# A change to a kernel

A Trainium2 kernel in Tile. Each change is traced through the code before it is run; then its result is given, and at the end why.

## The inputs

From the reference program:

~~~python
D_MODEL = 1024
BATCH = 1
SEQ = 256
DEPTH = 2
HEAD_DIM = 64
SB_HEADS = 8
MOBA_HEADS = 8
SB_WIDTH = SB_HEADS * HEAD_DIM
MOBA_WIDTH = MOBA_HEADS * HEAD_DIM
SB_Q_BLOCK = 128
MOBA_BLOCK = 256
MOBA_TOPK = 3
MOBA_Q_CHUNK = 128
ROPE_THETA = 500000.0
ROPE_DIM = HEAD_DIM // 4
D_FF = -(-8 * D_MODEL // (3 * 256)) * 256
DEEPNORM_ALPHA = (2 * DEPTH) ** 0.25
DEEPNORM_BETA = (8 * DEPTH) ** -0.25
LN_EPS = 1e-5
IN_COLS = 3 * SB_WIDTH + 3 * MOBA_WIDTH + 2 * D_MODEL
kernel_name = "hybrid_stickbreaking_moba_swiglu_deepnorm"
_drawn_inputs = setup_inputs
def setup_inputs(seed: int = 0) -> dict:
    key = jax.random.key(seed)
    ks = jax.random.split(key, 12)
    nrm = lambda k, shape, s: jax.random.normal(k, shape, jnp.float32) * s
    L = DEPTH
    return {
        "x": jax.random.normal(ks[0], (BATCH, SEQ, D_MODEL), jnp.float32),
        "w_in": nrm(ks[1], (L, D_MODEL, IN_COLS), D_MODEL ** -0.5),
        "w_branch_sb": nrm(ks[2], (L, SB_WIDTH, D_MODEL), SB_WIDTH ** -0.5),
        "w_branch_moba": nrm(ks[3], (L, MOBA_WIDTH, D_MODEL), MOBA_WIDTH ** -0.5),
        "w_out": nrm(ks[4], (L, D_MODEL, D_MODEL), D_MODEL ** -0.5 * DEEPNORM_BETA),
        "ln_mix_g": 1.0 + nrm(ks[5], (L, D_MODEL), 0.02),
        "ln_mix_b": nrm(ks[6], (L, D_MODEL), 0.02),
        "w_ffn_gate": nrm(ks[7], (L, D_MODEL, D_FF), D_MODEL ** -0.5),
        "w_ffn_up": nrm(ks[8], (L, D_MODEL, D_FF), D_MODEL ** -0.5),
        "w_ffn_down": nrm(ks[9], (L, D_FF, D_MODEL), D_FF ** -0.5 * DEEPNORM_BETA),
        "ln_ffn_g": 1.0 + nrm(ks[10], (L, D_MODEL), 0.02),
        "ln_ffn_b": nrm(ks[11], (L, D_MODEL), 0.02),
    }
def setup_inputs(seed=0):
    import zlib
    import numpy as np
    out = dict(_drawn_inputs(seed))
    spreads = {}
    factors = {}
    for name, (base, spread) in spreads.items():
        noise = np.random.default_rng([zlib.crc32(name.encode()), seed]).standard_normal(out[name].shape)
        drawn = base * np.exp(spread * noise) if base else spread * noise
        out[name] = __import__('jax').numpy.asarray(drawn.astype(out[name].dtype))
    for name, factor in factors.items():
        out[name] = (out[name] * factor).astype(out[name].dtype)
    return out
~~~

## The kernel

This version passes the check below.

~~~python
from contextlib import ExitStack
import concourse.bass as bass
import concourse.tile as tile
from concourse import mybir
from concourse._compat import with_exitstack
F32 = mybir.dt.float32
F32R = mybir.dt.float32r
AF = mybir.ActivationFunctionType
OP = mybir.AluOpType
AX = mybir.AxisListType
PSUM = bass.MemoryType.PSUM
P = 128
DEPTH = 2
D = 1024
S = 256
KC = D // P
DH = 64
WIDTH = 512
NPAIR = 4
D_FF = 2816
NFC = D_FF // P
ROPE = 16
THETA = 500000.0
ALPHA = (2 * DEPTH) ** 0.25
EPS = 1e-5
NEG = -1e30
GCOLS = 1024
NG_LAYER = 122
EARLY = [*range(8), 8, 14, 9, 15, 20, 24, 21, 25, *range(10, 14), *range(16, 20), 22, 23, *range(26, 40)]
NACT = 12
NWIDE = 4
NTOK_FC = 4
class Weave:
    def __init__(self):
        self.t = self.act_t = self.dve_t = self.pool_t = 0.0
        self.sides = []
        self.busy = False
    def act(self, e, n, f, *args, **kw):
        f(*args, **kw)
        self.act_t = max(self.act_t, e) + n / 1200.0 + ACT_FIXED
        return self.act_t + HOP
    def dve(self, e, n, f, *args, **kw):
        f(*args, **kw)
        self.dve_t = max(self.dve_t, e) + n / 960.0 + DVE_FIXED
        return self.dve_t + HOP
    def pool(self, e, f, *args, **kw):
        f(*args, **kw)
        self.pool_t = max(self.pool_t, e) + 0.3
        return self.pool_t + HOP
    def add(self, gen, due=0.0, last=False):
        side = [gen, due]
        self.sides.insert(len(self.sides) if last or not self.sides else len(self.sides) - 1, side)
        return side
    def _step(self, side):
        self.busy = True
        try:
            side[1] = next(side[0])
        except StopIteration:
            self.sides.remove(side)
        self.busy = False
    def tick(self):
        if self.busy:
            return
        for side in list(self.sides):
            while side in self.sides and side[1] <= self.t:
                self._step(side)
    def start(self, gen):
        side = self.add(gen)
        if not self.busy:
            self._step(side)
        return side
    def finish(self, sides):
        left = [s for s in sides if s in self.sides]
        while left:
            side = min(left, key=lambda s: s[1])
            self._step(side)
            left = [s for s in left if s in self.sides]
class WeightStream:
    def __init__(self, nc, pool, w, total, weave, rings):
        self.nc, self.pool, self.w, self.total, self.weave = nc, pool, w, total, weave
        self.loaded, self.split = 0, NWHOLE
        self.done = -1
        self.current = 0
        self.rings = rings
        self._lay()
        self.dma_t = 1.7
        self.raw, self.parts, self.there, self.ready = {}, {}, {}, {}
    def _lay(self):
        self.place, self.after, there, c = [], [], [], 0
        for g in range(self.total):
            c += (shift(g % NG_LAYER) - c) % LINES
            if c + GCOLS > RING:
                c = shift(g % NG_LAYER)
            hit = [m for m, b in there if b < c + GCOLS and c < b + GCOLS]
            there = [(m, b) for m, b in there if m not in hit] + [(g, c)]
            self.place.append(c)
            self.after.append(max(hit, default=-1))
            c += GCOLS
    def _pieces(self, g):
        n = 2 if g < 4 else 1
        c = GCOLS // n
        return [slice(i * c, (i + 1) * c) for i in range(n)]
    def load(self, upto, between=lambda g, i: None):
        while self.loaded < min(upto, self.total):
            g = self.loaded
            t = self.pool.tile([P, GCOLS], F32, tag="raw", name=f"raw{g}", bufs=NRAW)
            for i, sl in enumerate(self._pieces(g)):
                self.nc.sync.dma_start(t[:, sl], self.w[place(g), :, sl])
                between(g, i)
            self.raw[g] = t
            self.dma_t = max(self.dma_t, self.ready.get(g - NRAW, 0.0) + 0.5) + 1.46
            self.there[g] = self.dma_t + 1.0
            self.loaded += 1
    def line(self):
        nc, weave = self.nc, self.weave
        while self.split < self.total:
            g = self.split
            ahead = g - self.current
            if self.after[g] > self.done:
                yield weave.t + 0.1
                continue
            if ahead >= LEAD and max(weave.dve_t, weave.act_t) > weave.t + BACKLOG:
                yield weave.t + 0.2
                continue
            self.load(g + NRAW)
            if ahead > 0:
                yield self.there[g]
            hi, lo = (ring[:, self.place[g]:self.place[g] + GCOLS] for ring in self.rings)
            t = self.raw.pop(g)
            n = GCOLS // len(self._pieces(g))
            for sl in self._pieces(g):
                e = weave.act(self.there[g], n, nc.scalar.copy, hi[:, sl], t[:, sl])
            if g - self.current > 0:
                yield e
            for sl in self._pieces(g):
                e = weave.dve(e, n, nc.vector.tensor_sub, lo[:, sl], t[:, sl], hi[:, sl].bitcast(F32))
            self.parts[g], self.ready[g] = (hi, lo), e
            self.split += 1
            self.load(g + 1 + NRAW)
    def used(self, g):
        self.done = max(self.done, g)
    def take(self, g):
        self.current = max(self.current, g)
        while self.split <= g:
            self.weave._step(self.side)
        self.weave.t = max(self.weave.t, self.ready[g])
        return self.parts[g]
LINES = 64
RING = 10 * GCOLS + LINES
NRAW = 6
NWHOLE = 2
X_AFTER = {(0, 1): ((1, 0), (0, 1)), (1, 1): ((1, 1), (0, 2)), (2, 1): ((1, 2),)}
NSPLIT = 10
HOLD = 8
N_WARM = 6
LEAD = 2
BACKLOG = 0.37
HOP = 0.21
ACT_FIXED = 0.08
DVE_FIXED = 0.06
MARGIN = 0.29
def place(g):
    l, r = divmod(g, NG_LAYER)
    return l * NG_LAYER + (EARLY[r] if r < len(EARLY) else r)
def shift(r):
    if 8 <= r < 16 or 24 <= r < 48 or 64 <= r < 100:
        return 16
    return 0
@with_exitstack
def hybrid_trunk_kernel(ctx: ExitStack, tc: tile.TileContext, w, xT_in, x_in, ln_in,
                        ident_in, mask_in, rope_in, out):
    nc = tc.nc
    big = ctx.enter_context(tc.tile_pool(name="big", bufs=1))
    wpool = ctx.enter_context(tc.tile_pool(name="wpool", bufs=1))
    acts = ctx.enter_context(tc.tile_pool(name="acts", bufs=NACT))
    const = ctx.enter_context(tc.tile_pool(name="const", bufs=1))
    work = ctx.enter_context(tc.tile_pool(name="work", bufs=1))
    small = ctx.enter_context(tc.tile_pool(name="small", bufs=2))
    psM = ctx.enter_context(tc.tile_pool(name="psM", bufs=2, space=PSUM))
    psC = ctx.enter_context(tc.tile_pool(name="psC", bufs=2, space=PSUM))
    psB = ctx.enter_context(tc.tile_pool(name="psB", bufs=2, space=PSUM))
    ctx.enter_context(tc.manual_schedule())
    def unit(name, shape, dt=F32):
        return acts.tile(shape, dt, tag="u4", name=name)
    def pair_tiles(name, shape):
        return tuple(unit(f"{name}_{n}", shape, F32R) for n in ("hi", "lo"))
    def small_work(name, shape):
        return work.tile(shape, F32, tag="T", name=name, bufs=3)
    def wide_work(name, dt=F32):
        return work.tile([P, 2, 384], dt, tag="A", name=name, bufs=NWIDE)
    def bankM(name, shape):
        return psM.tile(shape, F32, tag="M", name=name)
    def bankC(name, shape):
        return psC.tile(shape, F32, tag="C", name=name)
    taken = [False]
    def banksB(name):
        return psB.tile([P, 2, 512], F32, tag="B", name=name)
    def turnB():
        while taken[0]:
            yield weave.t + 0.1
        taken[0] = True
    few = big.tile([P, 32], F32, name="few")
    zero, mhalf = few[:, 0:1], few[:, 1:2]
    xT_hi = big.tile([P, KC, S], F32R, name="xT_hi")
    xT_lo = big.tile([P, KC, S], F32R, name="xT_lo")
    xs = [big.tile([P, D], F32, name=f"x{t}") for t in range(2)]
    whi = big.tile([P, RING], F32R, name="whi")
    rope = big.tile([P, 2, 2, ROPE], F32, name="rope")
    wlo = big.tile([P, RING], F32R, name="wlo")
    weave = Weave()
    ws = WeightStream(nc, wpool, w, DEPTH * NG_LAYER, weave, (whi, wlo))
    act, dve, pool = weave.act, weave.dve, weave.pool
    xT_raw = [unit(f"xT_raw{t}", [P, KC, P]) for t in range(2)]
    ident = const.tile([P, P], F32, name="ident")
    ends = const.tile([P, 384], F32, name="ends")
    mask = const.tile([P, 2, P], F32, name="mask")
    warm = small.tile([P, 1], F32, tag="nmu", name="warm")
    nc.gpsimd.memset(ends, 0.0)
    nc.gpsimd.memset(ends[:, P - 1::2 * P], 1.0)
    nc.vector.memset(zero, 0.0)
    nc.vector.memset(mhalf, -0.5)
    nc.scalar.activation(warm, zero, AF.Sigmoid)
    idle = unit("idle", [P, 512], F32R)
    nc.vector.memset(idle.bitcast(F32), 0.0)
    busy = bankC("busy", [P, 512])
    for i in range(N_WARM):
        nc.tensor.matmul(busy, idle[:, :P], idle, start=True, stop=True)
    def load_xT(t, ks):
        nc.sync.dma_start(xT_raw[t][:, ks, :], xT_in[:, t, ks, :])
    def split_xT(t, ks):
        n = (ks.stop - ks.start) * P
        hi = xT_hi[:, ks, t * P:(t + 1) * P]
        e = act(ws.dma_t, n, nc.scalar.copy, hi, xT_raw[t][:, ks, :])
        dve(e, n, nc.vector.tensor_sub, xT_lo[:, ks, t * P:(t + 1) * P], xT_raw[t][:, ks, :], hi.bitcast(F32))
    kcs = [slice(0, 2), slice(2, 4), slice(4, 8)]
    ws.side = weave.add(ws.line(), last=True)
    load_xT(0, kcs[0])
    def between(g, i):
        for t, k in X_AFTER.get((g, i), ()):
            load_xT(t, kcs[k])
    ws.load(4, between)
    for k in range(2):
        for t in range(2):
            split_xT(t, kcs[k])
    for k in range(4, KC, 2):
        split_xT(0, slice(k, k + 2))
        ws.take(k // 2)
        split_xT(1, slice(k, k + 2))
    weave.t = 4.5
    def late_loads():
        nc.sync.dma_start(ident, ident_in)
        nc.sync.dma_start(rope, rope_in)
        nc.sync.dma_start(mask, mask_in)
        yield 60.0
        for t in range(2):
            nc.sync.dma_start(xs[t], x_in[t * P:(t + 1) * P, :])
    weave.add(late_loads(), 12.0)
    def mm(o, a, b, start, stop):
        nc.tensor.matmul(o, a, b, start=start, stop=stop)
        n = 1
        for d in b.shape[1:]:
            n *= d
        weave.t += (max(n, 256) / 2400.0 + 0.002) * a.shape[0] / P
    def mm3(o, s_hi, s_lo, m_hi, m_lo, start, stop):
        mm(o, s_hi, m_hi, start, False)
        mm(o, s_hi, m_lo, False, False)
        mm(o, s_lo, m_hi, False, stop)
        weave.tick()
    def transpose(o, a):
        nc.tensor.transpose(o, a, ident)
        weave.t += 0.11
    def pe_after(e):
        weave.t = max(weave.t, e)
    def pe_done():
        return weave.t + HOP
    def split_line(hi, lo, src, n, e):
        e = act(e, n, nc.scalar.copy, hi, src)
        yield e
        return dve(e, n, nc.vector.tensor_sub, lo, src, hi.bitcast(F32))
    def split_to(hi, lo, src, n):
        return weave.start(split_line(hi, lo, src, n, pe_done()))
    def whole(o, g, t, first):
        raw = ws.raw[g].rearrange("p (k c) -> p k c", k=2)
        for k in range(2):
            nc.tensor.matmul(o, xT_raw[t][:, 2 * g + k, :], raw[:, k, :], start=first and k == 0, stop=False)
            weave.t += 4 * WIDTH / 2400.0
            weave.tick()
    def tok_major(o, g, t, first, last, k0):
        if g < NWHOLE:
            return whole(o, g, t, first)
        hi, lo = ws.take(g)
        hi = hi.rearrange("p (k c) -> p k c", k=2)
        lo = lo.rearrange("p (k c) -> p k c", k=2)
        for k in range(2):
            ts = slice(t * P, (t + 1) * P)
            mm3(o, xT_hi[:, k0 + k, ts], xT_lo[:, k0 + k, ts], hi[:, k, :], lo[:, k, :],
                first and k == 0, last and k == 1)
    def both_tokens(name, g0, put):
        acc = [banksB(f"{name}{t}")[:, 0, :] if g0 == 4 else bankM(f"{name}{t}", [P, WIDTH]) for t in range(2)]
        order = ((0, 0), (1, 0), (0, 1), (1, 1), (0, 2), (1, 2), (0, 3)) if g0 <= 4 else \
            ((0, 0), (0, 1), (0, 2), (1, 0), (1, 1), (0, 3), (1, 2))
        for t, k in order + ((1, 3),):
            tok_major(acc[t], g0 + k, t, k == 0, k == 3, 2 * k)
            if t == 1:
                ws.used(g0 + k)
            if k == 3:
                put(t, acc[t])
    def feat_major(o, g):
        hi, lo = ws.take(g)
        hi = hi.rearrange("p (k c) -> p k c", k=KC)
        lo = lo.rearrange("p (k c) -> p k c", k=KC)
        for k in range(KC):
            mm3(o, hi[:, k, :], lo[:, k, :], xT_hi[:, k, :], xT_lo[:, k, :], k == 0, k == KC - 1)
        ws.used(g)
    def token_out(o, g, t, s_hi, s_lo, first, last):
        hi, lo = ws.take(g)
        ts = slice(t * P, (t + 1) * P)
        for c0, ps in o:
            cs = slice(c0, c0 + ps.shape[-1])
            mm3(ps, s_hi[:, ts], s_lo[:, ts], hi[:, cs], lo[:, cs], first, last)
    ROWS = [slice(h * DH, (h + 1) * DH) for h in range(2)]
    def scaled_line(hi, lo, src, n, c, e):
        e = act(e, n, nc.scalar.activation, hi, src, AF.Copy, scale=c)
        yield e
        return dve(e, n, nc.vector.scalar_tensor_tensor, lo, src, c, hi.bitcast(F32), op0=OP.mult, op1=OP.subtract)
    def rope_line(name, ps, t, put):
        tmp = small_work(f"{name}_tok{t}", [P, 8, DH])
        e = act(pe_done(), WIDTH, nc.scalar.copy, tmp, ps.rearrange("p (h d) -> p h d", d=DH))
        yield e
        half = ROPE // 2
        a = small.tile([P, 8, ROPE], F32, tag="ra", name=f"{name}_ra{t}", bufs=1)
        b = small.tile([P, 8, ROPE], F32, tag="rb", name=f"{name}_rb{t}", bufs=1)
        cc = rope[:, t, 0, None, :].to_broadcast([P, 8, ROPE])
        s0 = rope[:, t, 1, None, :half].to_broadcast([P, 8, half])
        s1 = rope[:, t, 1, None, half:].to_broadcast([P, 8, half])
        mul = nc.vector.tensor_mul
        dve(e, P, mul, a, tmp[:, :, :ROPE], cc)
        dve(e, P // 2, mul, b[:, :, :half], tmp[:, :, half:ROPE], s0)
        dve(e, P // 2, mul, b[:, :, half:], tmp[:, :, :half], s1)
        e = dve(e, 2 * P, nc.vector.tensor_add, tmp[:, :, :ROPE], a, b)
        yield e + MARGIN
        tp = bankC(f"{name}_tp{t}", [P, NPAIR, P])
        flat = tmp.rearrange("p h d -> p (h d)")
        pe_after(e)
        for p in range(NPAIR):
            transpose(tp[:, p, :], flat[:, p * P:(p + 1) * P])
        yield pe_done()
        yield from put(tp, slice(t * P, (t + 1) * P), pe_done())
    PARTS = ((0, P), (P, 384))
    def scores(name, q, k, m, p0):
        ss = [banksB(f"{name}_s{j}") for j in range(2)]
        for j, s in enumerate(ss):
            for qs, ks in ((slice(0, P), slice(0, P)), (slice(P, S), slice(0, S))):
                for n, (a, b) in enumerate(((0, 0), (0, 1), (1, 0))):
                    for h, r in enumerate(ROWS):
                        mm(s[:, h, qs.start:qs.start + ks.stop], q[a][r, p0 + j, qs], k[b][r, p0 + j, ks],
                           n == 0, n == 2)
        e = pe_done()
        yield e
        ends_ = []
        for s in ss:
            diag = s.rearrange("p h (a c) -> p h a c", c=256)[:, :, :, :P]
            ends_.append(dve(e, 512, nc.vector.tensor_add, diag, diag,
                             mask[:, m, None, None, :].to_broadcast([P, 2, 2, P])))
        return ss, ends_
    def weighted(name, d, wts, v, oT, es, due=None):
        yield max(es) + MARGIN
        pTs = [banksB(f"{name}_pT{j}") for j in range(2)]
        pe_after(max(es))
        for pT, wt in zip(pTs, wts):
            for h in range(2):
                for c in range(3):
                    cs = slice(c * P, (c + 1) * P)
                    transpose(pT[:, h, cs], wt[:, h, cs])
        e = pe_done()
        yield e
        for j in range(2):
            parts = [wide_work(f"{name}_p{n}{j}", F32R) for n in ("hi", "lo")]
            e = yield from split_line(*parts, pTs[j][:, :, :384], 768, e)
            if j == 1:
                taken[0] = False
            weave.start(product_line(f"{name}_o{j}", 2 * d + j, parts, v, oT, e, due))
    def product_line(name, p, parts, v, oT, e, due):
        yield e + MARGIN
        while due is not None and len(due) < 2:
            yield weave.t + 0.1
        pe_after(e)
        o = bankC(name, [P, 2, S])
        for h in range(2):
            va, vb = (x[:, 2 * p + h].rearrange("p a c -> p (a c)") for x in v)
            for n, part in enumerate(parts):
                mm(o[:, h, :], va, part[:, h, :S], h == n == 0, False)
            for n, part in enumerate(parts):
                mm(o[:, h, P:], vb, part[:, h, S:], False, h == n == 1)
        e = pe_done()
        yield e
        if not oT:
            oT.extend(pair_tiles(name[:4] + "o", [P, NPAIR, S]))
        low = small_work(f"{name}_low", [P, 2, S])
        both = small_work(f"{name}_both", [P, S])
        e = act(e, 2 * S, nc.scalar.copy, low[:DH], o[DH:])
        yield e
        for h, r in enumerate(ROWS):
            e = dve(e, S, nc.vector.tensor_add, both[r], o[:DH, h, :], low[:DH, h, :])
        yield e
        yield from split_line(oT[0][:, p, :], oT[1][:, p, :], both, S, e)
    def sb_line(name, d, q, q_there, ps, v, oT, done):
        k = work.tile([P, 2, 2, S], F32R, tag="sbk", name=f"{name}k")
        k = [k[:, n] for n in range(2)]
        e = yield from split_line(*k, ps, WIDTH, pe_done())
        e = max(e, q_there[0])
        yield e + MARGIN
        yield from turnB()
        pe_after(e)
        ss, es = yield from scores(name, q, k, 0, 0)
        ws_, fs = [], []
        for s, e in zip(ss, es):
            yield e
            keep, beta = (wide_work(f"{name}_{n}{len(ws_)}") for n in ("keep", "beta"))
            e1 = act(e, 768, nc.scalar.activation, keep, s[:, :, :384], AF.Sigmoid, scale=-1.0)
            e2 = act(e, 768, nc.scalar.activation, beta, s[:, :, :384], AF.Sigmoid)
            e1 = weave.pool(e1, nc.gpsimd.memset, keep[:, :, P - 1::2 * P], 0.0)
            ws_.append((keep, beta))
            fs.append((e1, e2))
        done.append(name)
        es = []
        for (keep, beta), (e1, e2) in zip(ws_, fs):
            yield e1
            for h in range(2):
                back = keep[:, h, ::-1]
                dve(e1, 2 * 384, nc.vector.tensor_tensor_scan, back, back, ends[:, ::-1], 1.0, OP.mult, OP.add)
            w, nxt = (x.rearrange("p h c -> p (h c)") for x in (beta, keep))
            es.append(dve(e2, 768, nc.vector.tensor_mul, w[:, :767], w[:, :767], nxt[:, 1:]))
        yield from weighted(name, d, [beta for _, beta in ws_], v, oT, es)
    def mb_line(name, d, q, k, v, oT, before, done, scored):
        while len(before) < 2:
            yield weave.t + 0.1
        while len(scored) < d:
            yield weave.t + 0.1
        yield from turnB()
        scored.append(name)
        ss, es = yield from scores(name, q, k, 1, 2 * d)
        work_, fs = [], []
        for s, e in zip(ss, es):
            nmax = small.tile([P, 2, 2], F32, tag="nmax", name=f"{name}_nmax{len(fs)}")
            for n, (a, b) in enumerate(PARTS):
                e = dve(e, 2 * (b - a), nc.vector.tensor_reduce, nmax[:, :, n], s[:, :, a:b],
                        axis=AX.X, op=OP.max, negate=True)
            work_.append((s, nmax))
            fs.append(e)
        exs, es = [], []
        for (s, nmax), e in zip(work_, fs):
            yield e
            ssum = small.tile([P, 2, 2], F32, tag="ssum", name=f"{name}_ssum{len(es)}")
            ex = wide_work(f"{name}_e{len(es)}")
            for h in range(2):
                for n, (a, b) in enumerate(PARTS):
                    e = act(e, b - a + 300, nc.scalar.activation, ex[:, h, a:b], s[:, h, a:b], AF.Exp,
                            bias=nmax[:, h, n:n + 1], accum_out=ssum[:, h, n:n + 1])
            exs.append((ex, ssum))
            es.append(e)
        done.append(name)
        fs = []
        for (ex, ssum), e in zip(exs, es):
            yield e
            rec = small.tile([P, 2, 2], F32, tag="rec", name=f"{name}_rec{len(fs)}")
            e = dve(e, 32, nc.vector.reciprocal, rec, ssum)
            for n, (a, b) in enumerate(PARTS):
                e = dve(e, 2 * (b - a), nc.vector.tensor_mul, ex[:, :, a:b], ex[:, :, a:b],
                        rec[:, :, n:n + 1].to_broadcast([P, 2, b - a]))
            fs.append(e)
        yield from weighted(name, d, [ex for ex, _ in exs], v, oT, fs, scored)
    halves = [slice(h * 512, (h + 1) * 512) for h in range(2)]
    def residual(e, x, cs, ps, sum_out=None):
        return dve(e, cs.stop - cs.start, nc.vector.scalar_tensor_tensor, x[:, cs], x[:, cs], ALPHA, ps,
                   op0=OP.mult, op1=OP.add, accum_out=sum_out)
    def scale_shift(e, x, cols, sub, op, scale, g, b, e_scale):
        for c in cols:
            dve(e, c.stop - c.start, nc.vector.scalar_tensor_tensor, x[:, c], x[:, c], sub, g[:, c],
                op0=op, op1=OP.mult)
        for c in cols:
            e = dve(e_scale, c.stop - c.start, nc.vector.scalar_tensor_tensor, x[:, c], x[:, c], scale,
                    b[:, c], op0=OP.mult, op1=OP.add)
            yield c, e
    def norm_line(name, t, junk, gb):
        x = xs[t]
        st = small.tile([P, 2], F32, tag="st", name=f"{name}_st{t}")
        nmu = small.tile([P, 1], F32, tag="nmu", name=f"{name}_nmu{t}")
        ve = small.tile([P, 1], F32, tag="ve", name=f"{name}_ve{t}")
        e = pe_done()
        for h in range(2):
            e = residual(e, x, halves[h], junk[:, h, :], st[:, h:h + 1])
        e = dve(e, 16, nc.vector.tensor_scalar, nmu, st[:, 0:1], st[:, 1:2], -1.0 / D, op0=OP.add, op1=OP.mult)
        e2 = act(e, D + 100, nc.scalar.activation, junk, x.rearrange("p (h c) -> p h c", h=2), AF.Square,
                 bias=nmu, accum_out=ve)
        e2 = pool(e2, nc.gpsimd.tensor_scalar, ve, ve, 1.0 / D, EPS, op0=OP.mult, op1=OP.add)
        e2 = pool(e2, nc.gpsimd.tensor_tensor, ve, ve, mhalf, op=OP.pow)
        ends = [e for _, e in scale_shift(e, x, halves, nmu, OP.add, ve, *gb, e2)]
        for h in range(2):
            yield ends[h] + MARGIN
            tp = bankC(f"{name}_tp{t}{h}", [P, 4, P])
            pe_after(ends[h])
            for j in range(4):
                transpose(tp[:, j, :], x[:, (4 * h + j) * P:(4 * h + j + 1) * P])
            ks = slice(h * 4, (h + 1) * 4)
            ts = slice(t * P, (t + 1) * P)
            e = pe_done()
            yield e
            xT_ready[t] = yield from split_line(xT_hi[:, ks, ts], xT_lo[:, ks, ts], tp, 512, e)
    xT_ready = [0.0, 0.0]
    def last_norm(name, t, banks, gb, down):
        x = xs[t]
        st = small.tile([P, 3, 6], F32, tag="bn", name=f"{name}_bn{t}", bufs=1)
        mv = small.tile([P, 2], F32, tag="mv", name=f"{name}_mv{t}", bufs=1)
        ve = small.tile([P, 1], F32, tag="ve", name=f"{name}_ve{t}")
        cols = [slice(c0, c0 + ps.shape[-1]) for c0, ps in banks]
        if t == 0:
            down(banks)
        for i, (c0, ps) in enumerate(banks):
            if t == 1:
                down([(c0, ps)])
            residual(pe_done(), x, cols[i], ps)
            e = dve(0.0, cols[i].stop - c0, nc.vector.bn_stats, st[:, i, :], x[:, cols[i]])
        e = dve(e, 16, nc.vector.bn_aggr, mv, st[:, :len(banks), :])
        e2 = pool(e, nc.gpsimd.tensor_scalar, ve, mv[:, 1:2], EPS, None, op0=OP.add)
        e2 = pool(e2, nc.gpsimd.tensor_tensor, ve, ve, mhalf, op=OP.pow)
        for c, _ in scale_shift(e, x, cols, mv[:, 0:1], OP.subtract, ve, *gb, e2):
            nc.sync.dma_start(out[t * P:(t + 1) * P, c], x[:, c])
    def v_parts(name):
        return [unit(f"{name}{t}", [P, 2 * NPAIR, 2, DH], F32R) for t in range(2)]
    def split_v(v, ps):
        split_to(v[:, :, 0, :], v[:, :, 1, :], ps.rearrange("p (h c) -> p h c", c=DH), WIDTH)
    def load_gb(l, i):
        tiles = []
        for j in range(2):
            a = unit(f"ln{l}{i}{j}", [P, D])
            nc.sync.dma_start(a, ln_in[4 * l + 2 * i + j].partition_broadcast(P))
            tiles.append(a)
        return tiles
    norms = []
    for l in range(DEPTH):
        G = l * NG_LAYER
        L = f"l{l}"
        v_sb = v_parts(L + "vsb")
        q_mb = pair_tiles(f"{L}qmb", [P, NPAIR, S])
        def put_qmb(tp, ts, e):
            return scaled_line(*(q[:, :, ts] for q in q_mb), tp, WIDTH, 0.125, e)
        ropes = []
        def put_v(t, ps):
            split_v(v_sb[t], ps)
        def put_q(t, ps):
            ropes.append(weave.start(rope_line(L + "qmb", ps, t, put_qmb)))
        if l == 0:
            both_tokens(f"{L}pv", G, put_v)
            both_tokens(f"{L}pq", G + 4, put_q)
        else:
            for t in range(2):
                weave.finish(norms[:t + 1])
                pe_after(xT_ready[t])
                for j, put in enumerate((put_v, put_q)):
                    ps = bankM(f"{L}pvq{j}{t}", [P, WIDTH])
                    for i in range(4):
                        g = G + 4 * j + i
                        tok_major(ps, g, t, i == 0, i == 3, 2 * i)
                        if t == 1:
                            ws.used(g)
                    put(t, ps)
        sides, sigmoids, exps, gates, waiting = [], [], [], [], []
        o_sb, o_mb, scored = [], [], []
        def sb_pairs(d, g):
            q = work.tile([P, 2, 2, S], F32R, tag="sbq", name=f"{L}sbq{d}")
            q, there = [q[:, n] for n in range(2)], [0.0]
            def q_line(ps):
                there[0] = 1e9
                there[0] = yield from scaled_line(*q, ps, WIDTH, 0.125, pe_done())
            for n, name in enumerate("qk"):
                ps = bankM(f"{L}p{name}{d}", [P, 2, S])
                for j in range(2):
                    feat_major(ps[:, j, :], g + 2 * n + j)
                if n == 0:
                    first = weave.start(q_line(ps))
            weave.finish([first])
            sides.append(weave.start(sb_line(f"{L}sb{d}", d, q, there, ps, v_sb, o_sb, sigmoids)))
        def gate(c, g):
            if c % 2 == 0:
                gates.append(unit(f"{L}gate{c // 2}", [P, 2, 2, S]))
            ps = bankM(f"{L}pg{c}", [P, 2, S])
            for b in range(2):
                feat_major(ps[:, b, :], g + b)
            dst = gates[c // 2][:, c % 2]
            if len(exps) == 2:
                act(pe_done(), 512, nc.scalar.activation, dst, ps, AF.Sigmoid)
            else:
                act(pe_done(), 512, nc.scalar.copy, dst, ps)
                waiting.append(dst)
        sb_pairs(0, G + 8)
        sb_pairs(1, G + 12)
        k_mb = pair_tiles(f"{L}kmb", [P, NPAIR, S])
        def put_kmb(tp, ts, e):
            return split_line(*(k[:, :, ts] for k in k_mb), tp, WIDTH, e)
        both_tokens(f"{L}pk", G + 16, lambda t, ps: ropes.append(weave.start(rope_line(L + "kmb", ps, t, put_kmb))))
        v_mb = v_parts(L + "vmb")
        both_tokens(f"{L}pu", G + 20, lambda t, ps: split_v(v_mb[t], ps))
        gate(0, G + 24)
        weave.finish(ropes)
        for d in range(2):
            sides.append(weave.add(mb_line(f"{L}mb{d}", d, q_mb, k_mb, v_mb, o_mb, sigmoids, exps, scored)))
        for c in range(1, KC):
            gate(c, G + 24 + 2 * c)
        weave.finish(sides)
        for dst in waiting:
            act(0.0, 512, nc.scalar.activation, dst, dst, AF.Sigmoid)
        gb = load_gb(l, 0)
        m_t = [pair_tiles(f"{L}m{i}", [P, 4, S]) for i in range(2)]
        def m_parts(c):
            return m_t[c // 4][0][:, c % 4, :], m_t[c // 4][1][:, c % 4, :]
        for c in range(KC):
            g = G + 40 + c
            hi, lo = ws.take(g)
            hi = hi.rearrange("p (b k n) -> p b k n", b=2, k=4)
            lo = lo.rearrange("p (b k n) -> p b k n", b=2, k=4)
            ps = bankM(f"{L}pb{c}", [P, 2, S])
            for b, o in enumerate((o_sb, o_mb)):
                for k in range(4):
                    mm3(ps[:, b, :], hi[:, b, k, :], lo[:, b, k, :],
                        o[0][:, k, :], o[1][:, k, :], k == 0, k == 3)
            ws.used(g)
            mt = small_work(f"{L}mt{c}", [P, 2, S])
            dve(pe_done(), 512, nc.vector.tensor_mul, mt, gates[c // 2][:, c % 2], ps)
            e = dve(0.0, S, nc.vector.tensor_add, mt[:, 0, :], mt[:, 0, :], mt[:, 1, :])
            weave.add(split_line(*m_parts(c), mt[:, 0, :], S, e), e)
        norms = []
        for t in range(2):
            acc = banksB(f"{L}pw{t}")
            for c in range(KC):
                token_out([(512 * h, acc[:, h, :]) for h in range(2)], G + 48 + c, t, *m_parts(c), c == 0, c == KC - 1)
                if t == 1:
                    ws.used(G + 48 + c)
            norms.append(weave.start(norm_line(f"{L}a", t, acc, gb)))
        h_t = [pair_tiles(f"{L}h{i}", [P, 4, S]) for i in range((NFC + 3) // 4)]
        def h_parts(c):
            return h_t[c // 4][0][:, c % 4, :], h_t[c // 4][1][:, c % 4, :]
        def h_line(name, ps, j, t):
            sg = small_work(name, [P, 256])
            e = act(pe_done(), 256, nc.scalar.activation, sg, ps[:, :256], AF.Sigmoid)
            yield e
            dve(e, 256, nc.vector.tensor_mul, sg, sg, ps[:, :256])
            e = dve(e, 256, nc.vector.tensor_mul, sg, sg, ps[:, 256:])
            yield e + MARGIN
            tp = bankC(name + "T", [P, 2, P])
            pe_after(e)
            for i in range(2):
                transpose(tp[:, i, :], sg[:, i * P:(i + 1) * P])
            ts = slice(t * P, (t + 1) * P)
            e = pe_done()
            yield e
            yield from split_line(h_t[0][0][:, 2 * j:2 * j + 2, ts], h_t[0][1][:, 2 * j:2 * j + 2, ts], tp, 256, e)
        def swiglu_line(name, ps, hi, lo):
            sg = small_work(name, [P, S])
            e = act(pe_done(), S, nc.scalar.activation, sg, ps[:, 0, :], AF.Sigmoid)
            yield e
            dve(e, S, nc.vector.tensor_mul, sg, sg, ps[:, 0, :])
            e = dve(e, S, nc.vector.tensor_mul, sg, sg, ps[:, 1, :])
            yield e
            yield from split_line(hi, lo, sg, S, e)
        sides = []
        for t in range(2):
            weave.finish(norms[:t + 1])
            pe_after(xT_ready[t])
            for j in range(2):
                ps = bankM(f"{L}pft{t}{j}", [P, 512])
                for i in range(4):
                    g = G + 56 + 4 * j + i
                    tok_major(ps, g, t, i == 0, i == 3, 2 * i)
                    if t == 1:
                        ws.used(g)
                sides.append(weave.start(h_line(f"{L}sg{t}{j}", ps, j, t)))
        for c in range(NTOK_FC, NFC):
            ps = bankM(f"{L}pf{c}", [P, 2, S])
            for b in range(2):
                feat_major(ps[:, b, :], G + 56 + 2 * c + b)
            weave.start(swiglu_line(f"{L}sf{c}", ps, *h_parts(c)))
        weave.finish(sides)
        gb = load_gb(l, 1)
        acc = [banksB(f"{L}pd{t}") for t in range(2 if l < DEPTH - 1 else 1)]
        banks = [[(512 * h, a[:, h, :]) for h in range(2)] for a in acc]
        if l == DEPTH - 1:
            banks.append([(0, bankM(f"{L}pe0", [P, 512])), (512, bankM(f"{L}pe1", [P, 512])[:, :256]),
                          (768, bankC(f"{L}pe2", [P, 512])[:, :256])])
        g = G + 100
        for c in range(NFC - HOLD):
            for t in range(2):
                token_out(banks[t], g + c, t, *h_parts(c), c == 0, False)
            ws.used(g + c)
        norms = []
        for t in range(2):
            def down(part, t=t):
                for c in range(NFC - HOLD, NFC):
                    token_out(part, g + c, t, *h_parts(c), False, c == NFC - 1)
                    if t == 1:
                        ws.used(g + c)
            if l < DEPTH - 1:
                down(banks[t])
                norms.append(weave.start(norm_line(f"{L}b", t, acc[t], gb)))
            else:
                last_norm(f"{L}b", t, banks[t], gb, down)
        weave.finish(norms[:1])
def _granules(a, l):
    import numpy as np
    def blk(wt, k0, nk, c0, n):
        return wt[k0 * P:(k0 + nk) * P, c0:c0 + n].reshape(nk, P, n).transpose(1, 0, 2)
    w_in, w_o = a["w_in"][l], a["w_out"][l]
    w_br = (a["w_branch_sb"][l], a["w_branch_moba"][l])
    w_g, w_u, w_d = a["w_ffn_gate"][l], a["w_ffn_up"][l], a["w_ffn_down"][l]
    gr = []
    for c0 in (1024, 1536):
        gr += [blk(w_in, 2 * i, 2, c0, 512) for i in range(4)]
    qk = [[blk(w_in, 0, KC, c0 + p * P, P) for c0 in (0, 512)] for p in range(NPAIR)]
    k_mb, v_mb = ([blk(w_in, 2 * i, 2, c0, 512) for i in range(4)] for c0 in (2048, 2560))
    gate = [[blk(w_in, 0, KC, c0 + c * P, P) for c0 in (3072, 4096)] for c in range(KC)]
    for part in (qk[0], k_mb, qk[1], v_mb, qk[2], gate[0], qk[3], *gate[1:]):
        gr += part
    for c in range(KC):
        gr.append(np.stack([blk(wb, 0, 4, c * P, P) for wb in w_br], axis=1))
    gr += [blk(w_o, c, 1, 0, D) for c in range(KC)]
    for j in range(2):
        gr += [np.concatenate([blk(m, 2 * i, 2, j * 256, 256) for m in (w_g, w_u)], axis=2)
               for i in range(4)]
    for c in range(NTOK_FC, NFC):
        gr += [blk(m, 0, KC, c * P, P) for m in (w_g, w_u)]
    gr += [blk(w_d, c, 1, 0, D) for c in range(NFC)]
    assert len(gr) == NG_LAYER
    return [g.reshape(P, GCOLS) for g in gr]
def _constants():
    import numpy as np
    f = np.float32
    i = np.arange(P)
    ident = np.eye(P, dtype=f)
    sb = np.where(i[None, :] < i[:, None], f(0), f(NEG)).astype(f)
    mb = np.where(i[None, :] <= i[:, None], f(0), f(NEG)).astype(f)
    mask = np.stack([sb, mb], axis=1)
    inv_freq = f(THETA) ** (-np.arange(0, ROPE, 2, dtype=f) / f(ROPE))
    ang = np.arange(S, dtype=f)[:, None] * inv_freq[None, :]
    cos, sin = np.cos(ang), np.sin(ang)
    rope = np.stack([np.concatenate([cos, cos], 1), np.concatenate([-sin, sin], 1)], axis=1)
    rope = rope.reshape(2, P, 2, ROPE).transpose(1, 0, 2, 3)
    return ident, mask, rope.astype(f)
_OUTS = [((1, S, D), "float32")]
def kernel(**inputs):
    import numpy as _np
    import concourse.bacc as _bacc
    import concourse.tile as _tile
    from concourse import mybir as _mybir
    from concourse.bass_utils import run_bass_kernel_spmd as _run
    a = {n: _np.asarray(v) for n, v in inputs.items()}
    x = a["x"].reshape(S, D)
    ident, mask, rope = _constants()
    named = {
        "w": _np.stack([g for l in range(DEPTH) for g in _granules(a, l)]),
        "xT": x.reshape(2, P, KC, P).transpose(3, 0, 2, 1),
        "x": x,
        "ln": _np.stack([a[n][l] for l in range(DEPTH)
                         for n in ("ln_mix_g", "ln_mix_b", "ln_ffn_g", "ln_ffn_b")]),
        "ident": ident, "mask": mask, "rope": rope,
    }
    nc = _bacc.Bacc("TRN2", target_bir_lowering=False, num_devices=1)
    arrays, args = {}, []
    for name, v in named.items():
        v = _np.ascontiguousarray(v)
        arrays[f"in_{name}_dram"] = v
        args.append(nc.dram_tensor(f"in_{name}_dram", v.shape, _mybir.dt.from_np(v.dtype), kind="ExternalInput").ap())
    outs = []
    for i, (shape, dtype) in enumerate(_OUTS):
        dt = _mybir.dt.from_np(_np.dtype(dtype))
        outs.append(nc.dram_tensor(f"out_{i}_dram", shape, dt, kind="ExternalOutput").ap())
    with _tile.TileContext(nc) as tc:
        hybrid_trunk_kernel(tc, *args, outs[0].rearrange("b s d -> (b s) d"))
    r = _run(nc, [arrays], core_ids=[0])
    return r.results[0]["out_0_dram"]
~~~

## The check

Each version is built for the chip and then run in the instruction-level simulator with its race detector on. The run must end, and the outputs must be finite and agree with the reference within bounds. A version can fail by a data race, a semaphore race, a deadlock, NaN or inf, wrong values, a read of memory that it has not written, or a refusal by the build. The simulator fills memory that was never written with NaN and refuses most reads of bytes that still belong to an earlier tile. Tile gives a tile its slot at its first write; tiles of one tag take their slots in the order in which the code first writes them, while other ready work may be reordered; a deadlock over slots is found when the kernel is built. The race detector takes semaphore waits and drains, with what follows from them, as order. Queue order serves between TensorE's matmuls and transposes, except in the row-tile case below; on another engine it does not order a compute instruction's write after an earlier compute instruction's read, whatever the distance. It also counts as data races, when nothing orders them, two engines on one PSUM bank and 32-partition quadrant, reads included; two matmuls from different row tiles of one tiling mode into one bank and quadrant; and two Pool instructions in which different Q7 cores both read or both write the same 16 partitions, the cores being counted from each operand's start partition. A wait on an engine's compute instruction covers its earlier compute instructions. Most reads of SBUF or PSUM bytes last written under another tensor's name are refused, padding included.

## Change 1, to the kernel above

~~~diff
--- before.py
+++ after.py
@@ -28,7 +28,7 @@
 NG_LAYER = 122
 EARLY = [*range(8), 8, 14, 9, 15, 20, 24, 21, 25, *range(10, 14), *range(16, 20), 22, 23, *range(26, 40)]
 NACT = 12
-NWIDE = 4
+NWIDE = 2
 NTOK_FC = 4
 class Weave:
     def __init__(self):
@@ -187,12 +187,12 @@
     def small_work(name, shape):
         return work.tile(shape, F32, tag="T", name=name, bufs=3)
     def wide_work(name, dt=F32):
-        return work.tile([P, 2, 384], dt, tag="A", name=name, bufs=NWIDE)
+        return work.tile([P, 2, 2, 384], dt, tag="A", name=name, bufs=NWIDE)
     def bankM(name, shape):
         return psM.tile(shape, F32, tag="M", name=name)
     def bankC(name, shape):
         return psC.tile(shape, F32, tag="C", name=name)
-    taken = [False]
+    taken, busyC = [False], [0.0]
     def banksB(name):
         return psB.tile([P, 2, 512], F32, tag="B", name=name)
     def turnB():
@@ -375,8 +375,9 @@
         e = pe_done()
         yield e
         for j in range(2):
-            parts = [wide_work(f"{name}_p{n}{j}", F32R) for n in ("hi", "lo")]
-            e = yield from split_line(*parts, pTs[j][:, :, :384], 768, e)
+            parts = work.tile([P, 2, 6, P], F32R, tag="A", name=f"{name}_p{j}", bufs=NWIDE)
+            e = yield from split_line(parts[:, :, ::2], parts[:, :, 1::2],
+                                      pTs[j][:, :, :384].rearrange("p h (a c) -> p h a c", c=P), 768, e)
             if j == 1:
                 taken[0] = False
             weave.start(product_line(f"{name}_o{j}", 2 * d + j, parts, v, oT, e, due))
@@ -384,25 +385,32 @@
         yield e + MARGIN
         while due is not None and len(due) < 2:
             yield weave.t + 0.1
+        while busyC[0] > weave.t:
+            yield min(busyC[0], weave.t + 0.1)
+        busyC[0] = 1e9
         pe_after(e)
-        o = bankC(name, [P, 2, S])
-        for h in range(2):
+        os = [bankC(f"{name}{h}", [P, 2, 2, P]) for h in range(2)]
+        for h, o in enumerate(os):
+            o = o.rearrange("p a n c -> p (a n c)")
             va, vb = (x[:, 2 * p + h].rearrange("p a c -> p (a c)") for x in v)
-            for n, part in enumerate(parts):
-                mm(o[:, h, :], va, part[:, h, :S], h == n == 0, False)
-            for n, part in enumerate(parts):
-                mm(o[:, h, P:], vb, part[:, h, S:], False, h == n == 1)
+            mm(o, va, parts[:, h, :4].rearrange("p a c -> p (a c)"), True, False)
+            mm(o[:, S:], vb, parts[:, h, 4:].rearrange("p a c -> p (a c)"), False, True)
         e = pe_done()
         yield e
         if not oT:
             oT.extend(pair_tiles(name[:4] + "o", [P, NPAIR, S]))
-        low = small_work(f"{name}_low", [P, 2, S])
-        both = small_work(f"{name}_both", [P, S])
-        e = act(e, 2 * S, nc.scalar.copy, low[:DH], o[DH:])
+        low = small_work(f"{name}_low", [P, 2, 2, P])
+        both = small_work(f"{name}_both", [P, 2, P])
+        for h, o in enumerate(os):
+            e = act(e, S, nc.scalar.copy, low[:DH, h], o[DH:, :, 0, :])
         yield e
-        for h, r in enumerate(ROWS):
-            e = dve(e, S, nc.vector.tensor_add, both[r], o[:DH, h, :], low[:DH, h, :])
+        for h, o in enumerate(os):
+            dve(e, S, nc.vector.tensor_add, low[:DH, h], o[:DH, :, 1, :], low[:DH, h])
+        for h, o in enumerate(os):
+            e = dve(e, S, nc.vector.tensor_add, both[ROWS[h]], o[:DH, :, 0, :], low[:DH, h])
+        busyC[0] = e
         yield e
+        both = both.rearrange("p a c -> p (a c)")
         yield from split_line(oT[0][:, p, :], oT[1][:, p, :], both, S, e)
     def sb_line(name, d, q, q_there, ps, v, oT, done):
         k = work.tile([P, 2, 2, S], F32R, tag="sbk", name=f"{name}k")
@@ -416,7 +424,8 @@
         ws_, fs = [], []
         for s, e in zip(ss, es):
             yield e
-            keep, beta = (wide_work(f"{name}_{n}{len(ws_)}") for n in ("keep", "beta"))
+            two = wide_work(f"{name}_kb{len(ws_)}")
+            keep, beta = two[:, 0], two[:, 1]
             e1 = act(e, 768, nc.scalar.activation, keep, s[:, :, :384], AF.Sigmoid, scale=-1.0)
             e2 = act(e, 768, nc.scalar.activation, beta, s[:, :, :384], AF.Sigmoid)
             e1 = weave.pool(e1, nc.gpsimd.memset, keep[:, :, P - 1::2 * P], 0.0)
@@ -452,7 +461,7 @@
         for (s, nmax), e in zip(work_, fs):
             yield e
             ssum = small.tile([P, 2, 2], F32, tag="ssum", name=f"{name}_ssum{len(es)}")
-            ex = wide_work(f"{name}_e{len(es)}")
+            ex = wide_work(f"{name}_e{len(es)}")[:, 0]
             for h in range(2):
                 for n, (a, b) in enumerate(PARTS):
                     e = act(e, b - a + 300, nc.scalar.activation, ex[:, h, a:b], s[:, h, a:b], AF.Exp,
~~~

### Trace

1. The diff, hunk by hunk.
 - `NWIDE` 4 to 2: tag "A" slots.
 - `wide_work` shape becomes [P,2,2,384].
 - `busyC = [0.0]` is added beside `taken`.
 - `weighted`: hi and lo share one F32R tile [P,2,6,P] on tag "A", with even blocks hi and odd blocks lo.
 - `product_line`: waits on `busyC`; two C banks per product instead of one; four matmuls instead of eight; ACT copies of `o[DH:, :, 0, :]`; four DVE adds; `low` is [P,2,2,P], `both` [P,2,P].
 - `sb_line`: `keep` and `beta` are halves of one tile.
 - `mb_line`: `ex` is half 0 of a wide tile.

2. Space. Tag "A" was 4 × 2·384·4 = 12288 bytes. It is now 2 × 2·2·384·4 = 12288, and [2,6,128] fp32 is also 6144 per slot. Tag "T": `low` is 2·2·128·4 = 2048 as before. A C tile is 2048 bytes, one bank, and `psC` still has two. Nothing grows.

3. Is the product still the same sum? `pT` blocks c=0,1,2 are (q0,k0), (q1,k0), (q1,k1). With `::2` hi and `1::2` lo, `parts[:, h, :4]` is hi0, lo0, hi1, lo1: 512 columns against `va`. `parts[:, h, 4:]` is hi2, lo2, accumulated against `vb` into `o[:, S:]`, columns 256..511, the q1 hi and lo columns. The view [P, a, n, c] agrees. Rows 0..63 hold v_hi, rows 64..127 v_lo. The result is vlo·phi (ACT copy), plus vhi·plo (`o[:DH, :, 1, :]`), plus vhi·phi (`o[:DH, :, 0, :]`). Only lo·lo is dropped, far below the other terms.

4. Accumulation flags. Each head has its own bank. The first matmul starts over all 512 columns, and the second adds on columns 256..511. The Trainium skill's PSUM page says a first matmul clears the bank's bits and a later one adds where a bit is set. Both use all 128 rows, so there are no separate row tiles. 512 fp32 columns is exactly one bank. This closes.

5. Operands. The ACT split writes [P,2,3,P] from a matching PSUM view. `tensor_sub` has one PSUM input and one SBUF input. `low[:DH, h]` pairs with `o[:DH, ...]`, again one PSUM input. Neither has two PSUM inputs, and outputs are fp32-sized. The Pool memset touches only `keep` in SBUF. `ex` leaves half 1 unwritten, but transposes read only `wt[:, h, cs]` of half 0. `two[:, 0]` merges "(h c)" contiguously to 768 columns, so the 767-column multiply stays inside it. All bytes read are written under their own name.

6. Slots inside one line. `sb_line` fills both slots with kb0 and kb1. `weighted` emits all 24 transposes over both `wts` before p0 is written, so p0 follows kb0 and p1 follows kb1. For mb, p0 and p1 follow e0 and e1 alike. No self-wait.

7. Slots across lines. `taken[0] = False` comes when p1's split is emitted, while its product is still pending. Can the next line's second wide tile be written on ACT before p1's matmuls are issued? Take mb0's products and mb1, with t0 the end of mb1's scores. Masks cost 2×0.59 and reductions 2×0.92 on DVE, and each second reduction starts a `HOP` after the first, so `fs[1]` is about t0+3.9, where e1's first write is issued. Product 0 goes out at t0, its ACT copies at t0+0.85, and its adds queue behind those DVE ops: `busyC` is about t0+5.4. Product 1's matmuls are therefore issued after e1's write, and ACT waits there for PE. Before the change, e0 and e1 needed only product 0's two slots.

8. Is a write issued before the releasing reader fatal by itself? `load_gb(l, 1)` answers it: h_t holds 6 pairs = 12 tiles of "u4" with NACT = 12, and its DMAs are issued before `token_out` reads h. That passes, so each engine waits on its own queue and only a true cycle matters.

9. Does step 7 close a cycle? Product 1 needs p1 (split earlier), v, and the C banks. Product 0's ACT copies were issued at t0+0.85, before e1, and its adds stand on DVE behind reductions that need nothing from the blocked ACT op. PE ahead of product 1 runs about 1.3 µs of gate work. A granule lasts 24×0.109 = 2.6 µs, and `line` lets granule current+1 be split whatever the backlog. PE thus reaches product 1 without a weight copy queued behind e1. The gate's M bank has a second buffer. No cycle here.

10. sb0's products against sb1. kb1 is written near t0+1.6 and product 1 goes near t0+2.9, in `both_tokens` for `pk`, where a new granule may come every 1.29 µs. The estimate puts sb1's scores past step (1,1), where at most (0,3) takes a new granule. The margin is small but exists.

11. `busyC` guards products against products only. `rope_line` also takes bankC. If the kmb `tp0` transposes fell between kb1's write and product 1, its ACT copy would stand behind kb1, kb1 would wait for product 1, and product 1 for tp0's bank: a cycle. By the estimate kmb0 transposes come about 2 µs after its last granule, around the end of that window. The printed timing model does not settle it by hand; it remains the chief deadlock risk.

12. Product lines against product lines. `busyC[0] = 1e9` holds the second until the first has issued its adds, so both C banks have their readers issued first. `busyC[0] = e` then releases by `weave.t`, which PE work advances.

13. `weave.finish(sides)` does not cover product lines. The branch loop reads `o_mb` slice k=3 about 2.3 µs after gates end, and serialization delays mb1's last product by about 2.5 µs. Gates 1..7 with attention take about 44 µs on PE; two mb lines take roughly 38 µs, and the last split is issued near 44.6 against a read near 46.6. It closes by estimate, with little room. A late write would be a read of unwritten memory.

14. Tag "T" with three slots: `low` of product 1 comes after product 0's adds, so there is less pressure than before.

15. Weighing. Arithmetic, banks, shapes and sizes close exactly. What remains depends on modelled time: first the C-bank and wide-slot cycle of step 11 (deadlock), then the late `o_mb` of step 13. Neither follows with certainty. The riskiest new access is e1's write over p1's slot, closed by `busyC[0] = e` letting product 1 issue before PE needs a blocked weight copy. The forecast is a narrow pass.

Verdict before the run: it passes the check (chance of passing: 56 in 100).

### Result

The version passed the check.

## Why change 1 passed

A near version read memory that it had not written, or went out of bounds:

~~~text
RuntimeError: Attempt to read data for sbuf tensor l0sbo_hi_694 (id: 70) accessed memory that's uninitialized
~~~

From that version to this one:

~~~diff
--- before.py
+++ after.py
@@ -387,5 +387,5 @@
             yield weave.t + 0.1
         while busyC[0] > weave.t:
-            yield busyC[0]
+            yield min(busyC[0], weave.t + 0.1)
         busyC[0] = 1e9
         pe_after(e)
~~~

The place most easily broken is the wait on `busyC` in `product_line`. A running product sets `busyC[0] = 1e9` and replaces it only after its adds are issued. `tick` steps a side only when `side[1] <= self.t`. Product lines are started by `weave.start(product_line(...))` and are not in `sides`, so `weave.finish(sides)` never forces them. A waiter must therefore get a due time that `weave.t` can reach. `yield min(busyC[0], weave.t + 0.1)` gives that: the waiter asks again soon and sees the real time once `busyC[0] = e` is stored.

The near version has `yield busyC[0]`. A product that arrives while another holds the banks is parked at 1e9 and not resumed, even after `busyC[0] = e`. Its `split_line` into `oT[0][:, p, :]` is then never issued, while the branch loop still reads `o[0][:, k, :]` for all four k. The message names `l0sbo_hi`, the tile made by `pair_tiles(name[:4] + "o", ...)` in layer 0's stick-breaking branch. It does not say which slice; likely that of a product which met a held `busyC`. The rule deciding the case is the scheduler's own code; the message confirms the unwritten read.

On a chip. No chip run of this version is shown, and a pass in the simulator leaves that open.

The trace in hindsight. The forecast was right. Step 13 came nearest: it saw that `weave.finish(sides)` leaves product lines out and that a missing `o` slice would be an unwritten read. It sought the danger in timing margins, and step 12 credited `busyC[0] = e` alone, without the `min(...)` poll that makes the release visible to a waiter. Step 6 is false in "all 24 transposes": 2 tiles × 2 heads × 3 blocks is 12; the order it concludes still holds. Steps 9, 10, 11 and 13 rest on estimated times. The pass settles, for the checker's build and run, the deadlock doubts of steps 9 to 11 and the late `o_mb` read of step 13.

To carry over. When a hand-written generator scheduler gains a lock with a sentinel time, check that a waiter never yields the sentinel as its due time, and whether anything forces that generator to finish before its output is read.
